# A change to a kernel

A Trainium2 kernel in raw Bass. Each change is traced through the code before it is run; then its result is given, and at the end why.

## The inputs

From the reference program:

~~~python
D_MODEL = 1024
BATCH = 1
SEQ = 1024
DEPTH = 1
DEC_BATCH = 8
DEC_SEQ = 4
PAST_LEN = 8192
PAGE_SIZE = 128
D_A = D_MODEL // 2
H_A = 4
DK = D_A // H_A
DV = D_A // H_A
D_B = D_MODEL - D_A
POOL_WINDOWS = (2, 4, 8, 16)
POOL_GROUP = D_B // len(POOL_WINDOWS)
POOL_HIST = max(POOL_WINDOWS) - 1
D_MIX = D_A + D_B
D_IN = 4 * D_A + D_B
CHUNK = 64
N_EXPERTS = 32
TOP_K = 4
D_FF = 1024
SWIGLU_LIMIT = 7.0
SWIGLU_ALPHA = 1.702
EPS = 1e-6
kernel_name = "hymba_hgrn2_pool_moe_adaln_step"
_drawn_inputs = setup_inputs
def setup_inputs(seed: int = 0) -> dict:
    key = jax.random.key(seed)
    ks = jax.random.split(key, 24)
    f32 = jnp.float32
    nrm = lambda k, shp, s: jax.random.normal(k, shp, f32) * s
    return {
        "x_prompt": nrm(ks[0], (BATCH, SEQ, D_MODEL), 1.0),
        "x_sample": nrm(ks[1], (DEC_BATCH, DEC_SEQ, D_MODEL), 1.0),
        "state_hgrn": nrm(ks[2], (DEPTH, DEC_BATCH, H_A, DK, DV), 0.5),
        "state_pool": nrm(ks[3], (DEPTH, DEC_BATCH, POOL_HIST, D_B), 1.0),
        "c_prompt": nrm(ks[4], (BATCH, D_MODEL), 1.0),
        "c_sample": nrm(ks[5], (DEC_BATCH, D_MODEL), 1.0),
        "w_ada": nrm(ks[6], (DEPTH, D_MODEL, 6 * D_MODEL), 0.5 * D_MODEL ** -0.5),
        "b_ada": nrm(ks[7], (DEPTH, 6 * D_MODEL), 0.02),
        "norm1": 1.0 + nrm(ks[8], (DEPTH, D_MODEL), 0.02),
        "norm2": 1.0 + nrm(ks[9], (DEPTH, D_MODEL), 0.02),
        "w_in": nrm(ks[10], (DEPTH, D_MODEL, D_IN), D_MODEL ** -0.5),
        "lower_bounds": nrm(ks[11], (DEPTH + 1, D_A), 0.5),
        "hgrn_norm": 1.0 + nrm(ks[12], (DEPTH, H_A, DV), 0.02),
        "w_pool": nrm(ks[13], (DEPTH, len(POOL_WINDOWS), POOL_GROUP, POOL_GROUP), POOL_GROUP ** -0.5),
        "pool_scale": 1.0 + nrm(ks[14], (DEPTH, D_B), 0.1),
        "w_out": nrm(ks[15], (DEPTH, D_MIX, D_MODEL), D_MIX ** -0.5),
        "w_router": nrm(ks[16], (DEPTH, D_MODEL, N_EXPERTS), D_MODEL ** -0.5),
        "b_router": nrm(ks[17], (DEPTH, N_EXPERTS), 0.01),
        "w_gu": nrm(ks[18], (DEPTH, N_EXPERTS, D_MODEL, 2 * D_FF), D_MODEL ** -0.5),
        "b_gu": nrm(ks[19], (DEPTH, N_EXPERTS, 2 * D_FF), 0.02),
        "w_down": nrm(ks[20], (DEPTH, N_EXPERTS, D_FF, D_MODEL), D_FF ** -0.5),
        "b_down": nrm(ks[21], (DEPTH, N_EXPERTS, D_MODEL), 0.02),
        "final_norm": 1.0 + nrm(ks[22], (D_MODEL,), 0.02),
    }
def setup_inputs(seed=0):
    import zlib
    import numpy as np
    out = dict(_drawn_inputs(seed))
    spreads = {}
    factors = {'norm1': 3.156,
     'norm2': 3.0,
     'hgrn_norm': 5.531,
     'b_router': 20.056,
     'b_gu': 8.0,
     'b_down': 42.403,
     'final_norm': 7.897}
    for name, (base, spread) in spreads.items():
        noise = np.random.default_rng([zlib.crc32(name.encode()), seed]).standard_normal(out[name].shape)
        drawn = base * np.exp(spread * noise) if base else spread * noise
        out[name] = __import__('jax').numpy.asarray(drawn.astype(out[name].dtype))
    for name, factor in factors.items():
        out[name] = (out[name] * factor).astype(out[name].dtype)
    return out
~~~

## The kernel

This version passes the check below. Parts that the changes do not touch are left out, as marked.

~~~python
from contextlib import ExitStack
import concourse.bass as bass
from concourse import mybir
F32 = mybir.dt.float32
F32R = mybir.dt.float32r
I32 = mybir.dt.int32
U32 = mybir.dt.uint32
ALU = mybir.AluOpType
ACT = mybir.ActivationFunctionType
AX = mybir.AxisListType.X
P = 128
D = 1024
KT = D // P
H = 4
HW = H * P
D_IN = 4 * HW + HW
WINDOWS = (2, 4, 8, 16)
HIST = max(WINDOWS) - 1
NTOK = 1024
NB, TS = 8, 4
NS = NB * TS
TILES = NTOK // P
NT = NTOK + NS
NC = 1 + NB
MODS = 6
SH1, SC1, G1, SH2, SC2, G2 = range(MODS)
E = 32
TOPK = 4
FF = 1024
# ... lines 30 to 32 left out
EPS = 1e-6
# ... lines 34 to 36 left out
REGION = 12 * ITEM
SLOTS = E * REGION
GROUP, BLOCK = 4, 24
ITEMS = -(-(E + NT * TOPK // ITEM) // BLOCK) * BLOCK
ROWS = NT + P
# ... lines 42 to 44 left out
class Signals(dict):
    def __init__(self, nc, phase):
        super().__init__()
        self.nc, self.phase = nc, phase
    def __missing__(self, name):
        self[name] = self.nc.alloc_semaphore(f"{self.phase}_{name}")
        return self[name]
    def clear(self):
        self.nc.clear_and_free_semaphores(list(self.values()))
# ... lines 54 to 153 stand in the diff
        def sb(name, shape, dt=F32):
            return ctx.enter_context(nc.sbuf_tensor(name, shape, dt))
        pdense, ident = keep["pdense"], keep["ident"]
        w_in = sb("w_in", [P, KT, D_IN])
        w_out = sb("w_out", [P, KT, D])
        w_pool = sb("w_pool", [P, H, P])
        w_rt = sb("w_rt", [P, KT, E])
# ... lines 161 to 167 stand in the diff
        oml = sb("oml", [P, H])
        eps = sb("eps", [P, 1])
# ... lines 170 to 174 left out
        seqmask = sb("seqmask", [NS, NB])
# ... lines 176 to 179 left out
        RAMP = max(WINDOWS)
        icnt = sb("icnt", [P, H, RAMP])
        x = sb("x", [P, D])
        xr = sb("xr", [P, D])
        h = sb("h", [P, D])
        h2 = sb("h2", [P, D])
        hT = sb("hT", [P, KT * P])
        f, q, k, lf, b, eb, kend, dk = (sb(n, [P, HW]) for n in ("f", "q", "k", "lf", "b", "eb", "kend", "dk"))
        sgf, sgq, qb = f, q, q
        v, gs = sb("v", [P, HW]), sb("gs", [P, HW])
        lev = [sb(f"lev{i}", [P, HW]) for i in range(2)]
        A = sb("A", [P, HW])
        S = sb("S", [P, HW])
        kT = dk
        o = kend
        wd = lf
        vx = sb("vx", [P, H, HIST + P])
        pw1 = sb("pw1", [P, H * NB * (HIST + TS - 1)])
        pw2 = sb("pw2", [P, (H - 1) * (HIST + P - 3)])
# ... lines 199 to 211 left out
        slotc = sb("slotc", [P, TOPK], I32)
        entry = sb("entry", [P, TOPK, 3], I32)
        im = {n: f[:, j * E:(j + 1) * E] for j, n in enumerate(("m", "t", "cum", "le", "lem", "hot"))}
        ic = sb("ic", [P, 16])
        tab_f = sb("tab_f", [ITEMS + 2, 3], I32)
        region0 = sb("region0", [P, E])
        iota_pi = sb("iota_pi", [P, 1], I32)
# ... lines 219 to 224 stand in the diff
        NBH = NB * H
        S0 = flat_in[:, 0:NBH * P].rearrange("p (b h v) -> p b h v", b=NB, h=H)
        Vz = flat_in[0:NS, NBH * P:2 * NBH * P].rearrange("p (b n) -> p b n", b=NB)
        Qz = flat_in[:, 2 * NBH * P:2 * NBH * P + H * NB * NS]
        hist = flat_in[0:NB * HIST, 3 * NBH * P:3 * NBH * P + HW]
        NV = H * NB * (HIST + TS)
        vxs = mul1[:, 0:NV].rearrange("p (h b t) -> p h b t", h=H, b=NB)
        vtc = mul1[:, NV:NV + H * NS]
        lvl_ps = (L0, L1)
        block = ctx.enter_context(nc.Block())
        mod = scratch["mod"]
# ... lines 236 to 258 stand in the diff
                sp.dma_start(xr[:, :], a["x_prompt"][0, bass.ds(t * P, P), :]).then_inc(s["xr_in"], 16)
            def store(t):
                sp.wait_ge(s["x1"], t + 1)
                sp.dma_start(scratch["x1"][bass.ds(t * P, P), :], xr[:, :]).then_inc(s["x1_out"], 16)
                sp.wait_ge(s["h2"], 2 * t + 2)
                sp.dma_start(scratch["h2"][bass.ds(t * P, P), :], h2[:, :]).then_inc(s["h2_out"], 16)
# ... lines 265 to 276 stand in the diff
                    sp.dma_start(dst[j * TS:(j + 1) * TS, :], mod[1 + j:2 + j, m * D:(m + 1) * D].broadcast_to([TS, D])).then_inc(s["rows_n"], 16)
            sp.wait_ge(s["mul1_s"], 1)
            sp.dma_start(x[0:NS, :], a["x_sample"].rearrange("b t d -> (b t) d")).then_inc(s["x_in"], 16)
# ... lines 280 to 295 left out
            sp.dma_start(scratch["x1"][NTOK:NT, :], xr[0:NS, :]).then_inc(s["x1_out"], 16)
            sp.wait_ge(s["h2"], 2 * TILES + 2)
            sp.dma_start(scratch["h2"][NTOK:NT, :], h2[0:NS, :]).then_inc(s["h2_out"], 16)
            sp.wait_ge(s["S_s"], NBH)
            sp.dma_start(out["S_s"][0].rearrange("b h k v -> k b h v"), S0).then_inc(s["st_out"], 16)
            sp.wait_ge(s["items"], 1)
# ... lines 302 to 312 stand in the diff
                    for c in range(4):
                        kt = half * 4 + c
# ... lines 315 to 437 left out
            def tile(t, NT_next):
                transpose_h(t + 1, NT_next)
                for j in range(LV):
                    if j == 1 and not first_tile(t):
# ... lines 442 to 447 stand in the diff
                project_v(t + 1, NT_next)
# ... lines 449 to 455 left out
                if not first_tile(t):
# ... lines 457 to 465 stand in the diff
                project_fq(m, P)
# ... lines 467 to 499 left out
            route(t, T)
# ... lines 501 to 506 stand in the diff
                act.wait_ge(s["ss" + tag], done)
                act.activation(rs[0:T, col:col + 1], ss[0:T, col:col + 1], ACT.Sqrt, scale=1.0 / D, bias=eps[0:T, :]).then_inc(s["root" + tag], 1)
            def norm_in(t, T):
                act.wait_ge(s["x_in"], t * 16 + 16)
                norm(x[0:T, :], T, 0, t + 1, "1")
            def h_low(t, T):
                act.wait_ge(s["hT_ps"], 2 * t + 1)
                act.activation(hT[:, 0:4 * T], T0[:, 0:4 * T], ACT.Copy).then_inc(s["hT_lo"], 1)
            def levels(t, T, blocks):
# ... lines 516 to 521 stand in the diff
                act.activation(sgf[:, 0:n], X0[:, 0:n], ACT.Sigmoid).then_inc(s["sgf"], 1)
            def gate_q(t, T):
                n = H * T
                act.wait_ge(s["q_mm"], t + 1)
                act.activation(sgq[:, 0:n], X1[:, 0:n], ACT.Sigmoid).then_inc(s["sgq"], 1)
# ... lines 527 to 573 left out
            def h2_low(t, T):
                act.wait_ge(s["h2T_ps"], 2 * t + 1)
                act.activation(hT[:, 0:4 * T], T0[:, 0:4 * T], ACT.Copy).then_inc(s["h2T_lo"], 1)
            def tile(t, after, next_T):
                h_low(t + 1, next_T)
# ... lines 579 to 584 stand in the diff
                log_f(t + 1, next_T)
                o_cols(t, P)
                if next_T == P:
                    keep_v(t + 1)
# ... lines 589 to 594 stand in the diff
                if after:
                    norm_in(t + 2, after)
            def tile_end(t, next_T):
# ... lines 598 to 607 stand in the diff
            gate_q(0, P)
# ... lines 609 to 642 left out
            act.wait_ge(s["vrow_out"], 16 + 16 * NB)
        @block.vector
        def _(dve):
# ... lines 646 to 651 stand in the diff
                dve.wait_ge(s["r" + tag], done)
            def norm_in(t, T):
                invert(T, 0, 1, "1", t + 1)
                for half in range(2):
                    cut = slice(half * 512, (half + 1) * 512)
                    dve.scalar_tensor_tensor(out=h[0:T, cut], in0=x[0:T, cut], scalar=rs[0:T, 0:1], in1=mul1[0:T, cut], op0=ALU.mult, op1=ALU.mult).then_inc(s["h0"], 1)
# ... lines 658 to 676 left out
                dve.tensor_tensor(dk[:, 0:n].rearrange("p (g c) -> p g c", c=G), bg[:, :, G - 1:G].broadcast_to([P, n // G, G]), bg, ALU.subtract).then_inc(s["dk"], 1)
            def gate_g(t, T):
                dve.wait_ge(s["sgg"], t + 1)
                dve.tensor_tensor(gs[0:T, :], gs[0:T, :], X3[0:T, :], ALU.mult).then_inc(s["gs"], 1)
            def levels(t, T, blocks):
# ... lines 682 to 686 left out
                    dve.sem_inc(s["met"], 1)
# ... lines 688 to 691 left out
                for i, B in enumerate(blocks):
# ... lines 693 to 695 left out
                    dl, dr, _ = halves(lev[i % 2][:, 0:n], B)
                    dve.tensor_tensor(dl, border.broadcast_to(list(left.shape)), left, ALU.subtract)
                    dve.tensor_tensor(dr, right, border.broadcast_to(list(left.shape)), ALU.subtract).then_inc(s["dlev"], 1)
                    if i == 1:
# ... lines 700 to 707 stand in the diff
                    last = dve.scalar_tensor_tensor(out=S[:, m * P:(m + 1) * P], in0=S[:, m * P:(m + 1) * P], scalar=eb[:, (m + 1) * P - 1:(m + 1) * P],
                                                    in1=L1[:, m * P:(m + 1) * P], op0=ALU.mult, op1=ALU.add)
# ... lines 710 to 739 left out
                    dve.tensor_tensor(h2[0:T, cut], h2[0:T, cut], add2[0:T, cut], ALU.add).then_inc(s["h2"], 1)
# ... lines 741 to 749 left out
                dve.sem_inc(s["met"], 1)
# ... lines 751 to 793 left out
                dve.tensor_copy(slotc[0:T, :], slotf[0:T, :]).then_inc(s["slotc"], 1)
            def tile(t, next_T, next_G):
# ... lines 796 to 802 left out
                pool_scaled(t, P)
# ... lines 804 to 809 stand in the diff
                if not first_tile(t):
                    weigh(t - 1, P)
                    place(t - 1, P)
                gate_g(t + 1, next_T)
# ... lines 814 to 834 stand in the diff
            norm_in(1, P)
# ... lines 836 to 920 left out
            dve.tensor_tensor(ic[0:M, 8:9], ic[0:M, 8:9], ic[0:M, 9:10], ALU.subtract).then_inc(s["im1"], 1)
            dve.wait_ge(s["im1"], 9)
            dve.tensor_tensor(ic[0:M, 7:8], ic[0:M, 7:8], ic[0:M, 8:9], ALU.add).then_inc(s["im1"], 1)
            dve.wait_ge(s["im1"], 10)
# ... lines 925 to 1009 stand in the diff
                w = ap.rearrange("p (j two c) -> p j two c", two=2, c=B)
                return w[:, :, 0, :], w[:, :, 1, :]
# ... lines 1012 to 1017 left out
                    pool.tensor_tensor(r, r, halves(q[:, 0:n], B)[1], ALU.mult).then_inc(s["lev"], 1)
            def keys(t, T):
                pool.wait_ge(s["f"], t + 1)
                pool.sem_inc(s["met"], 1)
# ... lines 1022 to 1026 left out
                pool.tensor_tensor(qb[:, 0:n], q[:, 0:n], eb[:, 0:n], ALU.mult).then_inc(s["qb"], 1)
# ... lines 1028 to 1031 left out
                pool.tensor_tensor(kend[:, 0:n], k[:, 0:n], dk[:, 0:n], ALU.mult).then_inc(s["kend"], 1)
# ... lines 1033 to 1047 left out
                    pool.tensor_tensor(dst, c[:, :, :, sh:width], c[:, :, :, 0:nw], ALU.add).then_inc(s["win"], 1)
                    pool.wait_ge(s["win"], 4 * t + g + 1)
                    pool.sem_inc(s["met"], 1)
# ... lines 1051 to 1055 left out
                    pool.tensor_scalar(d_out, full, 1.0 / w, 0.0, ALU.mult, ALU.add).then_inc(s["mean"], 1)
# ... lines 1057 to 1062 left out
                pool.sem_inc(s["met"], 1)
# ... lines 1064 to 1066 left out
                pool.tensor_tensor(gs[0:T, :], gs[0:T, :], hnorm[0:T, :], ALU.mult).then_inc(s["gn"], 1)
            def list_slots(t, T):
                pool.wait_ge(s["slotc"], t + 1)
                pool.sem_inc(s["met"], 1)
# ... lines 1071 to 1073 left out
            def listed(t):
                pool.wait_ge(s["listed"], 64 * t + 64)
                pool.sem_inc(s["slotc_free"], 1)
            def tile(t, next_T):
# ... lines 1078 to 1086 left out
                if not first_tile(t):
                    list_slots(t - 1, P)
# ... lines 1089 to 1095 stand in the diff
            pool.memset(reset_s[:, :], 1.0)
            pool.memset(seqmask[:, :], 1.0)
            for m in masks:
# ... lines 1099 to 1106 stand in the diff
            pool.memset(reset_s[:, :].rearrange("p (g t) -> p g t", t=TS)[:, :, 0:1], 0.0)
            pool.affine_select(out=seqmask[:, :], in_=seqmask[:, :], compare_op=ALU.is_ge, fill=0.0,
                               base=0, pattern=[[-TS, NB]], channel_multiplier=1).then_inc(s["c0"], 1)
            pool.wait_ge(s["c0"], 2)
            pool.affine_select(out=seqmask[:, :], in_=seqmask[:, :], compare_op=ALU.is_ge, fill=0.0,
                               base=TS - 1, pattern=[[TS, NB]], channel_multiplier=-1)
# ... lines 1113 to 1117 left out
            for B, r in rights:
                last = pool.affine_select(out=r, in_=r, compare_op=ALU.is_ge, fill=0.0, base=0,
                                          pattern=[[-2 * B, P // (2 * B)], [0, B]], channel_multiplier=1)
            last.then_inc(s["c0"], 1)
            pool.wait_ge(s["c0"], 4)
            for B, r in rights:
                last = pool.affine_select(out=r, in_=r, compare_op=ALU.is_ge, fill=0.0, base=B - 1,
                                          pattern=[[2 * B, P // (2 * B)], [0, B]], channel_multiplier=-1)
# ... lines 1126 to 1137 left out
            for g, w in enumerate(WINDOWS):
                last = pool.tensor_scalar(icnt[:, g, :], wd[:, 0:RAMP], float(w), 1.0, ALU.min, ALU.mult)
            last.then_inc(s["cnt"], 1)
# ... lines 1141 to 1146 stand in the diff
            decay_k(0, P)
# ... lines 1148 to 1182 left out
        def sb(name, shape, dt=F32):
            return ctx.enter_context(nc.sbuf_tensor(name, shape, dt))
# ... lines 1185 to 1208 left out
        sig, pair = sb("sigm", [P, 512]), sb("pair", [P, FF])
# ... lines 1210 to 1215 left out
        py = [ps("py0"), ps("py1")]
        pt = [ps("pt0"), ps("pt1")]
        block = ctx.enter_context(nc.Block())
# ... lines 1219 to 1261 left out
        def _(sp):
            sp.dma_start(table[:, :], scratch["table"].rearrange("i c -> (i c)").unsqueeze(0)).then_inc(s["table"], 16)
            for half in range(2):
                sp.dma_start(raw[KT + DN - 1][half * E:(half + 1) * E, :, :].rearrange("e u n -> e (u n)"), a["b_gu"][0]).then_inc(s["b_in"], 16)
            sp.wait_ge(s["table"], 16)
            def load(e, c):
                if c < KT:
                    dst, src = raw[c][:, :, :].rearrange("p u n -> p (u n)"), gu_view[bass.ds(e, 1), c].rearrange("o p n -> (o p) n")
                else:
                    dst, src = raw[c][:, :, :], dn_view[bass.ds(e, 1), :, 2 * (c - KT):2 * (c - KT) + 2, :].rearrange("o p k n -> (o p) k n")
                sp.dma_start(dst, src).then_inc(s[f"raw{c}"], 16)
            e0 = field(sp, 0, 1, E - 1)
            for c in range(KT + DN):
                if c == KT + DN - 1:
                    sp.wait_ge(s["bgu"], 1)
                load(e0, c)
            def reload(i, e_next, c):
                if c < KT:
                    wait_used(sp, i, FREED[c] - 1)
                else:
                    wait_used(sp, i, GU + 2 * (c - KT) + 1)
                load(e_next, c)
            def item(i):
                e_next = field(sp, i + 1, 1, E - 1)
                for c in range(RING // 2):
                    reload(i, e_next, c)
                with sp.If(field(sp, i + 1, 0, IDLE) < IDLE):
                    for c in range(RING // 2, KT + DN):
                        reload(i, e_next, c)
            each_item(sp, item)
# ... lines 1292 to 1302 left out
                pool.sem_inc(s["met"], 1)
# ... lines 1304 to 1310 left out
                pool.sem_inc(s["met"], 1)
# ... lines 1312 to 1325 left out
                pool.sem_inc(s["met"], 1)
# ... lines 1327 to 1333 left out
                    pool.sem_inc(s["met"], 1)
# ... lines 1335 to 1338 left out
                pool.sem_inc(s["met"], 1)
# ... lines 1340 to 1344 left out
                    pool.sem_inc(s["met"], 1)
# ... lines 1346 to 1369 left out
                pe.sem_inc(s["met"], 1)
# ... lines 1371 to 1420 left out
                        pe.sem_inc(s["met"], 1)
# ... lines 1422 to 1638 left out
def combination(nc, a, scratch, out, keep):
    s = Signals(nc, "cmb")
    with ExitStack() as ctx:
        def sb(name, shape, dt=F32):
            return ctx.enter_context(nc.sbuf_tensor(name, shape, dt))
        pdense, ident = keep["pdense"], keep["ident"]
        ALL = TILES + 1
        gate2, gate2_s, fnorm = sb("gate2", [P, D]), sb("gate2_s", [NS, D]), sb("fnorm", [P, D])
        bdown = sb("bdown", [E, D])
        eps = sb("epsc", [P, 1])
        pT = sb("pT", [E, ALL, P])
        acc = [sb(f"acc{t}", [P, D]) for t in range(ALL)]
# ... lines 1651 to 1656 left out
        block = ctx.enter_context(nc.Block())
        tiles = [(t, NS if t == TILES else P) for t in range(ALL)]
        @block.sync
        def _(sp):
            sp.dma_start(bdown[:, :], a["b_down"][0]).then_inc(s["bdown"], 16)
            for t, T in tiles:
                sp.dma_start(acc[t][0:T, :], scratch["acc"][t * P:t * P + T, :]).then_inc(s[f"acc{t}"], 16)
                sp.dma_start(x1[t][0:T, :], scratch["x1"][t * P:t * P + T, :]).then_inc(s[f"x1{t}"], 16)
        @block.tensor
        def _(pe):
            for t, T in tiles:
                last = pe.transpose(ppT[t // 4][0:E, t % 4 * P:t % 4 * P + T], pdense[0:T, t, :], ident[0:T, 0:T])
                if t % 4 == 3 or t == TILES:
                    last.then_inc(s["pT_ps"], 1)
            pe.wait_ge(s["bdown"], 16)
            for t, T in tiles:
                pe.wait_ge(s["pT"], t // 4 + 1)
                if t >= 2:
                    pe.wait_ge(s["biased"], t - 1)
                for c in range(2):
                    last = pe.matmul(pb[t % 2][c][0:T, :], pT[:, t, 0:T], bdown[:, c * 512:(c + 1) * 512], start=True, stop=True)
                last.then_inc(s["bias"], 1)
        @block.scalar
        def _(act):
            act.dma_start(gate2[:, :], scratch["mod"][0:1, G2 * D:].broadcast_to([P, D])).then_inc(s["rows"], 16)
            act.dma_start(fnorm[:, :], a["final_norm"].unsqueeze(0).broadcast_to([P, D])).then_inc(s["rows"], 16)
            for j in range(NB):
                act.dma_start(gate2_s[j * TS:(j + 1) * TS, :], scratch["mod"][1 + j:2 + j, G2 * D:].broadcast_to([TS, D])).then_inc(s["rows_s"], 16)
            for j in range(3):
                act.wait_ge(s["pT_ps"], j + 1)
                n = 4 if j < 2 else 1
                T = P if j < 2 else NS
                act.activation(pT[:, 4 * j:4 * j + n, 0:T], ppT[j][0:E, 0:n * T].rearrange("e (t c) -> e t c", t=n), ACT.Copy).then_inc(s["pT"], 1)
            act.wait_ge(s["epsc"], 1)
            for t, T in tiles:
                act.wait_ge(s["sum"], t + 1)
                act.activation(sq[0:T, :], acc[t][0:T, :], ACT.Square, accum_out=ss[0:T, t:t + 1]).then_inc(s["ss"], 1)
                act.wait_ge(s["ss"], t + 1)
                act.activation(r[0:T, t:t + 1], ss[0:T, t:t + 1], ACT.Sqrt, scale=1.0 / D, bias=eps[0:T, :]).then_inc(s["root"], 1)
        @block.gpsimd
        def _(pool):
            for t, T in tiles:
                pool.wait_ge(s["res"], t + 1)
                dst = out["y_s"].rearrange("b t d -> (b t) d") if t == TILES else out["y_p"][0, t * P:(t + 1) * P, :]
                pool.dma_start(dst, res[t % 3][0:T, :]).then_inc(s[f"out{t % 3}"], 16)
            for j in range(3):
                pool.wait_ge(s[f"out{j}"], 16 * (ALL // 3))
# ... lines 1704 to 1735 left out
def build(nc, a, out):
    def dram(name, shape, dt=F32):
        return nc.dram_tensor(name, shape, dt, kind="Internal").ap()
    scratch = {
# ... lines 1740 to 1746 left out
    with ExitStack() as ctx:
        keep = {
# ... lines 1749 to 1755 stand in the diff
OUTPUTS = {
    "y_p": (1, NTOK, D), "y_s": (NB, TS, D), "S_p": (1, 1, H, P, P), "H_p": (1, 1, HIST, HW),
# ... lines 1758 to 1772 left out
~~~

## The check

Each version is built for the chip and then run in the instruction-level simulator with its race detector on. The run must end, and the outputs must be finite and agree with the reference within bounds. A version can fail by a data race, a semaphore race, a deadlock, NaN or inf, wrong values, a read of memory that it has not written, or a refusal by the build. The simulator fills memory that was never written with NaN and refuses most reads of bytes that still belong to an earlier tile.

## Change 1, to the kernel above

~~~diff
--- before.py
+++ after.py
@@ -54,100 +54,6 @@
         self.nc.all_engine_barrier()
 def first_tile(t):
     return isinstance(t, int) and t == 0
-def modulation(nc, a, scratch):
-    NP = MODS * D // 512
-    BUF = 3
-    s = Signals(nc, "ada")
-    with ExitStack() as ctx:
-        def sb(name, shape, dt=F32):
-            return ctx.enter_context(nc.sbuf_tensor(name, shape, dt))
-        wada = [sb(f"wada{j}", [P, KT, 512]) for j in range(BUF)]
-        bada = [sb(f"bada{j}", [NC, 512]) for j in range(BUF)]
-        modt = [sb(f"modt{j}", [NC, 512]) for j in range(BUF)]
-        c9 = sb("c9", [NC, D])
-        sig = sb("sig", [NC, D])
-        ident = sb("identa", [P, P])
-        cT = sb("cT", [P, KT * NC])
-        blank = sb("blank", [P, SLOTS // P, 3], I32)
-        zero = sb("zero", [P, D])
-        pt = ctx.enter_context(nc.psum_tensor("pt", [P, 512], F32))
-        pm = [ctx.enter_context(nc.psum_tensor(f"pm{j}", [P, 512], F32)) for j in range(BUF)]
-        w_view = a["w_ada"][0].rearrange("(k p) n -> p k n", p=P)
-        block = ctx.enter_context(nc.Block())
-        @block.sync
-        def _(sp):
-            sp.dma_start(c9[0:1, :], a["c_prompt"]).then_inc(s["c_in"], 16)
-            sp.dma_start(c9[1:NC, :], a["c_sample"]).then_inc(s["c_in"], 16)
-            with sp.Fori(0, NP // BUF) as i:
-                for j in range(BUF):
-                    sp.wait_ge(s[f"w_free{j}"], i + 1)
-                    sp.wait_ge(s[f"mod_free{j}"], i + 1)
-                    cols = bass.ds((i * BUF + j) * 512, 512)
-                    sp.dma_start(wada[j][:, :, :], w_view[:, :, cols]).then_inc(s[f"w_in{j}"], 16)
-                    sp.dma_start(bada[j][:, :], a["b_ada"][0:1, cols].broadcast_to([NC, 512])).then_inc(s[f"b_in{j}"], 16)
-            sp.wait_ge(s["zero"], 1)
-            for r in range(0, ROWS, P):
-                n = min(P, ROWS - r)
-                sp.dma_start(scratch["acc"][r:r + n, :], zero[0:n, :]).then_inc(s["zero_out"], 16)
-            sp.wait_ge(s["zero_out"], 16 * -(-ROWS // P))
-        @block.gpsimd
-        def _(pool):
-            pool.memset(ident[:, :], 0.0).then_inc(s["ident0"], 1)
-            pool.wait_ge(s["ident0"], 1)
-            pool.affine_select(out=ident[:, :], in_=ident[:, :], compare_op=ALU.not_equal, fill=1.0,
-                               base=0, pattern=[[-1, P]], channel_multiplier=1).then_inc(s["ident"], 1)
-            pool.memset(zero[:, :], 0.0).then_inc(s["zero"], 1)
-            pool.memset(blank[:, :, :], 0).then_inc(s["blank"], 1)
-            pool.wait_ge(s["blank"], 1)
-            pool.iota(blank[:, :, 1].rearrange("p (w t) -> p w t", t=P), [[0, SLOTS // P // P], [1, P]], base=NT, channel_multiplier=0).then_inc(s["blank"], 1)
-            pool.wait_ge(s["blank"], 2)
-            pool.dma_start(scratch["slots"].rearrange("(p n) c -> p n c", p=P), blank[:, :, :]).then_inc(s["list_out"], 16)
-            pool.wait_ge(s["list_out"], 16)
-        @block.tensor
-        def _(pe):
-            for j in range(BUF):
-                pe.sem_inc(s[f"w_free{j}"], 1)
-            pe.wait_ge(s["ident"], 1)
-            pe.wait_ge(s["c_silu"], 1)
-            for k in range(KT):
-                last = pe.transpose(pt[:, k * NC:(k + 1) * NC], sig[:, k * P:(k + 1) * P], ident[0:NC, 0:NC])
-            last.then_inc(s["cT_ps"], 1)
-            pe.wait_ge(s["cT"], 1)
-            with pe.Fori(0, NP // BUF) as i:
-                for j in range(BUF):
-                    pe.wait_ge(s[f"w_in{j}"], i * 16 + 16)
-                    pe.wait_ge(s[f"mod_free{j}"], i + 1)
-                    for k in range(KT):
-                        last = pe.matmul(pm[j][0:NC, :], cT[:, k * NC:(k + 1) * NC], wada[j][:, k, :],
-                                         start=(k == 0), stop=(k == KT - 1))
-                    last.then_inc(s[f"w_free{j}"], 1)
-        @block.scalar
-        def _(act):
-            act.wait_ge(s["c_in"], 32)
-            act.activation(sig[:, :], c9[:, :], ACT.Sigmoid).then_inc(s["c_sig"], 1)
-            with act.Fori(0, NP // BUF) as i:
-                for j in range(BUF):
-                    act.wait_ge(s[f"mod{j}"], i + 1)
-                    act.dma_start(scratch["mod"][:, bass.ds((i * BUF + j) * 512, 512)], modt[j][:, :]).then_inc(s[f"mod_out{j}"], 16)
-            for j in range(BUF):
-                act.wait_ge(s[f"mod_out{j}"], 16 * (NP // BUF) + 16)
-        @block.vector
-        def _(dve):
-            for j in range(BUF):
-                dve.sem_inc(s[f"mod_free{j}"], 1)
-                dve.sem_inc(s[f"mod_out{j}"], 16)
-            dve.wait_ge(s["c_sig"], 1)
-            dve.tensor_tensor(sig[:, :], sig[:, :], c9[:, :], ALU.mult).then_inc(s["c_silu"], 1)
-            dve.wait_ge(s["cT_ps"], 1)
-            dve.tensor_copy(cT[:, :], pt[:, 0:KT * NC]).then_inc(s["cT"], 1)
-            with dve.Fori(0, NP // BUF) as i:
-                for j in range(BUF):
-                    dve.wait_ge(s[f"w_free{j}"], i + 2)
-                    dve.wait_ge(s[f"b_in{j}"], i * 16 + 16)
-                    dve.wait_ge(s[f"mod_out{j}"], i * 16 + 16)
-                    dve.tensor_tensor(modt[j][:, :], pm[j][0:NC, :], bada[j][:, :], ALU.add).then_inc(s[f"mod{j}"], 1)
-                    dve.engine_nop().then_inc(s[f"mod_free{j}"], 1)
-    s.clear()
 def mixing(nc, a, scratch, out, keep):
     s = Signals(nc, "mix")
     with ExitStack() as ctx:
@@ -161,7 +67,7 @@
         mul1, add1, gate1, mul2, add2 = (sb(n, [P, D]) for n in ("mul1", "add1", "gate1", "mul2", "add2"))
         hnorm = sb("hnorm", [P, HW])
         b_rt = sb("b_rt", [P, E])
-        small = sb("small", [3 * H, P])
+        small = sb("small", [P, P])
         cols = sb("cols", [P, 3 * H])
         lbd = sb("lbd", [P, H])
         lb = sb("lb", [P, H])
@@ -219,6 +125,14 @@
         iota_p = sb("iota_p", [P, 1])
         ramp = sb("ramp", [P, RAMP], I32)
         junk = mixT
+        PANELS = [2 * m + half for m in (SC1, SH1, G1, SC2, SH2, G2) for half in range(2)]
+        FIRST = 4
+        wada = [w_out[:, 4 * j:4 * j + 4, :].rearrange("p k n -> p (k n)").rearrange("p (k n) -> p k n", k=KT) for j in range(2)]
+        bada = [gate1[0:NC, j * 512:(j + 1) * 512] for j in range(2)]
+        modt = [mul2[0:NC, j * 512:(j + 1) * 512] for j in range(2)]
+        cT = add2[:, 0:KT * 32].rearrange("p (k c) -> p k c", c=32)
+        blank = add2[:, KT * 32:KT * 32 + 3 * P].bitcast(I32).rearrange("p (t c) -> p t c", c=3)
+        c9, sig = hT[0:NC, :], xr[0:NC, :]
         T0, T1, L0, L1, X0, X1, X2, X3 = (ctx.enter_context(nc.psum_tensor(n, [P, 512], F32))
                                           for n in ("T0", "T1", "L0", "L1", "X0", "X1", "X2", "X3"))
         flat_in = w_in[:, :, :].rearrange("p k n -> p (k n)")
@@ -236,23 +150,31 @@
         adds = ((mul1, SC1), (add1, SH1), (gate1, G1), (mul2, SC2), (add2, SH2))
         @block.sync
         def _(sp):
-            sp.dma_start(small[0:2 * H, :], a["lower_bounds"].rearrange("r (h p) -> (r h) p", p=P)).then_inc(s["small_in"], 16)
-            sp.dma_start(small[2 * H:3 * H, :], a["pool_scale"].rearrange("o (h p) -> (o h) p", p=P)).then_inc(s["small_in"], 16)
-            sp.dma_start(x[:, :], a["norm1"].broadcast_to([P, D])).then_inc(s["rows_in"], 16)
-            sp.dma_start(h[:, :], a["norm2"].broadcast_to([P, D])).then_inc(s["rows_in"], 16)
-            for dst, m in adds:
-                sp.dma_start(dst[:, :], mod[0:1, m * D:(m + 1) * D].broadcast_to([P, D])).then_inc(s["rows_in"], 16)
-            sp.dma_start(hnorm[:, :], a["hgrn_norm"].rearrange("o h p -> o (h p)").broadcast_to([P, HW])).then_inc(s["rows_in"], 16)
-            sp.dma_start(b_rt[:, :], a["b_router"].broadcast_to([P, E])).then_inc(s["rows_in"], 16)
-            for j in (1, 0, 4, 2, 3):
-                sp.dma_start(w_in[:, :, j * HW:(j + 1) * HW],
-                             a["w_in"][0].rearrange("(k p) n -> p k n", p=P)[:, :, j * HW:(j + 1) * HW]).then_inc(s[f"w_in{j}"], 16)
-                if j == 1:
-                    sp.wait_ge(s["x_free"], 1)
-                    sp.dma_start(x[:, :], a["x_prompt"][0, 0:P, :]).then_inc(s["x_in"], 16)
-            sp.dma_start(w_out[:, :, :], a["w_out"][0].rearrange("(k p) n -> p k n", p=P)).then_inc(s["w_out"], 16)
+            w_in_view = a["w_in"][0].rearrange("(k p) n -> p k n", p=P)
+            ada_view = a["w_ada"][0].rearrange("(k p) n -> p k n", p=P)
+            def panel(p):
+                j, n = p % 2, PANELS[p]
+                if p >= 2:
+                    sp.wait_ge(s["ada_mm"], p - 1)
+                    sp.wait_ge(s["modt"], p - 1)
+                sp.dma_start(wada[j], ada_view[:, :, n * 512:(n + 1) * 512]).then_inc(s[f"ada_in{j}"], 16)
+                sp.dma_start(bada[j], a["b_ada"][0:1, n * 512:(n + 1) * 512].broadcast_to([NC, 512])).then_inc(s[f"ada_in{j}"], 16)
+            def load_in(j):
+                sp.dma_start(w_in[:, :, j * HW:(j + 1) * HW], w_in_view[:, :, j * HW:(j + 1) * HW]).then_inc(s[f"w_in{j}"], 16)
+            sp.dma_start(c9[0:1, :], a["c_prompt"]).then_inc(s["c_in"], 16)
+            sp.dma_start(c9[1:NC, :], a["c_sample"]).then_inc(s["c_in"], 16)
+            panel(0)
+            panel(1)
+            sp.dma_start(x[:, :], a["x_prompt"][0, 0:P, :]).then_inc(s["x_in"], 16)
+            load_in(1)
+            panel(2)
+            panel(3)
+            for j in (0, 4, 2, 3):
+                load_in(j)
             sp.dma_start(w_pool[:, :, :], a["w_pool"][0].rearrange("g c d -> c g d")).then_inc(s["w_pool"], 16)
             sp.dma_start(w_rt[:, :, :], a["w_router"][0].rearrange("(k p) n -> p k n", p=P)).then_inc(s["w_rt"], 16)
+            for p in range(FIRST, FIRST + 2):
+                panel(p)
             sp.wait_ge(s["h1"], 2)
             sp.dma_start(x[:, :], a["x_prompt"][0, P:2 * P, :]).then_inc(s["x_in"], 16)
             def residual(t):
@@ -265,12 +187,23 @@
                 sp.wait_ge(s["x1_out"], t * 16 + 16)
                 sp.sem_inc(s["met"], 1)
             residual(0)
+            for p in range(FIRST + 2, len(PANELS)):
+                panel(p)
+            sp.wait_ge(s["ada_mm"], len(PANELS))
+            sp.dma_start(w_out[:, :, :], a["w_out"][0].rearrange("(k p) n -> p k n", p=P)).then_inc(s["w_out"], 16)
+            sp.wait_ge(s["zero"], 1)
+            for r in range(0, ROWS, P):
+                n = min(P, ROWS - r)
+                sp.dma_start(scratch["acc"][r:r + n, :].rearrange("p (w c) -> p w c", c=P),
+                             small[0:n, :].unsqueeze(1).broadcast_to([n, KT, P])).then_inc(s["zero_out"], 16)
             with sp.Fori(0, TILES - 2) as t:
                 sp.wait_ge(s["h1"], 2 * t + 4)
                 sp.dma_start(x[:, :], a["x_prompt"][0, bass.ds(t * P + 2 * P, P), :]).then_inc(s["x_in"], 16)
                 store(t)
                 residual(t + 1)
             sp.wait_ge(s["h1"], 2 * TILES)
+            for j in range(2):
+                sp.wait_ge(s[f"mod_out{j}"], 16 * len(PANELS) // 2)
             sp.dma_start(x[0:NS, :], a["norm1"].broadcast_to([NS, D])).then_inc(s["rows_n"], 16)
             for dst, m in adds[:2]:
                 for j in range(NB):
@@ -302,11 +235,22 @@
             sp.dma_start(scratch["table"], tab_f[:, :]).then_inc(s["tab_out"], 16)
             sp.wait_ge(s["tab_out"], 16)
             sp.wait_ge(s["st_out"], 16 * 3)
+            sp.wait_ge(s["zero_out"], 16 * -(-ROWS // P))
             sp.wait_ge(s["x1_out"], 16 * (TILES + 1))
             sp.wait_ge(s["h2_out"], 16 * (TILES + 2))
         LV = len(BLOCKS) + 1
         @block.tensor
         def _(pe):
+            def ada(p):
+                j, bank = p % 2, (L0, L1)[p % 2] if p < FIRST else T1
+                pe.wait_ge(s[f"ada_in{j}"], 32 * (p // 2) + 32)
+                if p >= 2:
+                    pe.wait_ge(s["modt"], p - 1 if p <= FIRST else p)
+                for kt in range(KT):
+                    for g in range(4):
+                        last = pe.matmul(bank[g * 32:(g + 1) * 32, 0:P], cT[:, kt, :], wada[j][:, kt, g * P:(g + 1) * P],
+                                         start=(kt == 0), stop=(kt == KT - 1))
+                last.then_inc(s["ada_mm"], 1)
             def transpose_h(t, T):
                 for half, bank in enumerate((T0, T1)):
                     pe.wait_ge(s["h1"], 2 * t + half + 1)
@@ -442,6 +386,8 @@
                         pe.wait_ge(s["lg"], t)
                     level(t, P, j)
                     project_fq(j, NT_next)
+                    if first_tile(t):
+                        ada(FIRST + j)
                 transpose_k(t, P)
                 mix(t, P, LV)
                 pooling(t, P)
@@ -457,9 +403,16 @@
                     pe.wait_ge(s["rank_used"], t)
                 pe.wait_ge(s["S"], t + 2)
                 route(t, P)
-            pe.wait_ge(s["consts"], 1)
+            pe.wait_ge(s["ident"], 1)
+            pe.wait_ge(s["c_silu"], 1)
+            for kt in range(KT):
+                last = pe.transpose(T1[:, kt * NC:(kt + 1) * NC], sig[:, kt * P:(kt + 1) * P], ident[0:NC, 0:NC])
+            last.then_inc(s["cT_ps"], 1)
             pe.wait_ge(s["small_in"], 32)
-            pe.transpose(T0[:, 0:3 * H], small[:, :], ident[0:3 * H, 0:3 * H]).then_inc(s["cols_ps"], 1)
+            pe.transpose(T0[:, 0:3 * H], small[0:3 * H, :], ident[0:3 * H, 0:3 * H]).then_inc(s["cols_ps"], 1)
+            pe.wait_ge(s["cT"], 1)
+            for p in range(FIRST):
+                ada(p)
             pe.wait_ge(s["cols"], 1)
             transpose_h(0, P)
             for m in range(2 * H):
@@ -501,6 +454,14 @@
             rank(t, T)
         @block.scalar
         def _(act):
+            def store_mod(p):
+                j, n = p % 2, PANELS[p]
+                act.wait_ge(s["modt"], p + 1)
+                act.dma_start(scratch["mod"][:, n * 512:(n + 1) * 512], modt[j]).then_inc(s[f"mod_out{j}"], 16)
+            def load_row(dst, m, name):
+                for j in range(2):
+                    act.wait_ge(s[f"mod_out{j}"], 16 * (PANELS.index(2 * m) // 2 + 1))
+                act.dma_start(dst[:, :], mod[0:1, m * D:(m + 1) * D].broadcast_to([P, D])).then_inc(s[name], 16)
             def norm(src, T, col, done, tag):
                 act.activation(junk[0:T, :], src, ACT.Square,
                                accum_out=ss[0:T, col:col + 1]).then_inc(s["ss" + tag], 1)
@@ -516,6 +477,8 @@
                 for i in range(len(blocks)):
                     act.wait_ge(s["dlev"], t * (LV - 1) + i + 1)
                     act.activation(lev[i % 2][:, 0:H * T], lev[i % 2][:, 0:H * T], ACT.Exp).then_inc(s["elev"], 1)
+                    if first_tile(t) and i:
+                        store_mod(FIRST + i - 1)
             def gate_f(t, T):
                 n = H * T
                 act.wait_ge(s["f_mm"], t + 1)
@@ -579,6 +542,9 @@
                 levels(t, P, BLOCKS)
                 k_rows(t, P)
                 gate_f(t + 1, next_T)
+                if first_tile(t):
+                    store_mod(len(PANELS) - 2)
+                    store_mod(len(PANELS) - 1)
                 act.wait_ge(s["o_mm"], t + 1)
                 gate_q(t + 1, next_T)
                 norm_o(t, P)
@@ -589,6 +555,13 @@
                 else:
                     keep_v_sample(t + 1)
                 decays(t + 1, next_T)
+                if first_tile(t):
+                    for j in range(2):
+                        act.wait_ge(s[f"mod_out{j}"], 16 * len(PANELS) // 2)
+                    act.wait_ge(s["mul1"], 1)
+                    act.dma_start(h2[:, :], a["norm2"].broadcast_to([P, D])).then_inc(s["rows2"], 16)
+                    for dst, m in adds[2:]:
+                        load_row(dst, m, "rows2")
                 if not first_tile(t):
                     soften(t - 1, P)
                 norm_out(t, P)
@@ -598,10 +571,21 @@
                 keep_i(t + 1, next_T)
                 gate_g(t + 1, next_T)
                 h2_low(t, P)
+            act.dma_start(small[0:2 * H, :], a["lower_bounds"].rearrange("r (h p) -> (r h) p", p=P)).then_inc(s["small_in"], 16)
+            act.dma_start(small[2 * H:3 * H, :], a["pool_scale"].rearrange("o (h p) -> (o h) p", p=P)).then_inc(s["small_in"], 16)
+            act.dma_start(h2[:, :], a["norm1"].broadcast_to([P, D])).then_inc(s["rows_in"], 16)
+            act.dma_start(hnorm[:, :], a["hgrn_norm"].rearrange("o h p -> o (h p)").broadcast_to([P, HW])).then_inc(s["rows_in"], 16)
+            act.dma_start(b_rt[:, :], a["b_router"].broadcast_to([P, E])).then_inc(s["rows_in"], 16)
+            act.wait_ge(s["c_in"], 32)
+            act.activation(sig, c9, ACT.Sigmoid).then_inc(s["c_sig"], 1)
             act.wait_ge(s["lbd"], 1)
             act.activation(lb[:, :], lbd[:, :], ACT.Sigmoid).then_inc(s["lb"], 1)
-            act.wait_ge(s["consts"], 1)
+            act.wait_ge(s["eps"], 1)
             norm_in(0, P)
+            for p in range(FIRST):
+                store_mod(p)
+            for dst, m in adds[:2]:
+                load_row(dst, m, "rows_in")
             h_low(0, P)
             norm_in(1, P)
             gate_f(0, P)
@@ -646,6 +630,14 @@
             def halves(ap, B):
                 w = ap.rearrange("p (j two c) -> p j two c", two=2, c=B)
                 return w[:, :, 0, :], w[:, :, 1, :], w[:, :, 0, B - 1:B]
+            def modulate(p):
+                j, bank = p % 2, (L0, L1)[p % 2] if p < FIRST else T1
+                dve.wait_ge(s["ada_mm"], p + 1)
+                if p >= 2:
+                    dve.wait_ge(s[f"mod_out{j}"], 16 * (p // 2))
+                for g in range(4):
+                    last = dve.tensor_tensor(modt[j][:, g * P:(g + 1) * P], bank[g * 32:g * 32 + NC, 0:P], bada[j][:, g * P:(g + 1) * P], ALU.add)
+                last.then_inc(s["modt"], 1)
             def invert(T, c, n, tag, done):
                 dve.wait_ge(s["root" + tag], done)
                 dve.reciprocal(rs[0:T, c:c + n], rs[0:T, c:c + n]).then_inc(s["r" + tag], 1)
@@ -700,8 +692,12 @@
                         take(0)
                     if i >= 2:
                         take(i - 1)
+                    if first_tile(t):
+                        modulate(FIRST + i)
                 take(len(blocks) - 1)
                 take(len(blocks))
+                if first_tile(t):
+                    modulate(len(PANELS) - 1)
             def carry_state(t):
                 dve.wait_ge(s["S_mm"], t + 1)
                 for m in range(H):
@@ -804,6 +800,10 @@
                 decays(t + 1, next_T, next_G)
                 if not first_tile(t):
                     choose(t - 1, P)
+                else:
+                    dve.wait_ge(s["rows2"], 16 * 4)
+                    dve.scalar_tensor_tensor(out=mul2[:, :], in0=mul2[:, :], scalar=1.0, in1=h2[:, :], op0=ALU.add, op1=ALU.mult).then_inc(s["mul2"], 1)
+                    dve.wait_ge(s["mul2"], 1)
                 residual(t, P)
                 norm_out(t, P)
             def tile_end(t, next_T):
@@ -814,21 +814,28 @@
                 h2_high(t, P)
             dve.sem_inc(s["h2_out"], 16)
             dve.sem_inc(s["slotc_free"], 1)
-            dve.wait_ge(s["cnt"], 1)
-            dve.reciprocal(icnt[:, :, :], icnt[:, :, :]).then_inc(s["icnt_r"], 1)
-            dve.memset(eps[:, :], EPS)
+            dve.memset(cT[:, :, :], 0.0).then_inc(s["cT0"], 1)
+            dve.memset(eps[:, :], EPS).then_inc(s["eps"], 1)
             dve.memset(A[:, :], 0.0)
             dve.memset(S[:, :], 0.0).then_inc(s["S"], 1)
+            dve.wait_ge(s["c_sig"], 1)
+            dve.tensor_tensor(sig, sig, c9, ALU.mult).then_inc(s["c_silu"], 1)
+            dve.wait_ge(s["cT_ps"], 1)
+            dve.wait_ge(s["cT0"], 1)
+            dve.tensor_copy(cT[:, :, 0:NC], T1[:, 0:KT * NC].rearrange("p (k c) -> p k c", k=KT)).then_inc(s["cT"], 1)
             dve.wait_ge(s["cols_ps"], 1)
             dve.tensor_copy(cols[:, :], T0[:, 0:3 * H]).then_inc(s["cols"], 1)
             dve.wait_ge(s["cols"], 1)
             dve.tensor_tensor(lbd[:, :], cols[:, 0:H], cols[:, H:2 * H], ALU.subtract).then_inc(s["lbd"], 1)
             dve.wait_ge(s["lb"], 1)
             dve.tensor_scalar(oml[:, :], lb[:, :], -1.0, 1.0, ALU.mult, ALU.add)
-            dve.wait_ge(s["rows_in"], 16 * 9)
-            dve.scalar_tensor_tensor(out=mul1[:, :], in0=mul1[:, :], scalar=1.0, in1=x[:, :], op0=ALU.add, op1=ALU.mult)
-            dve.scalar_tensor_tensor(out=mul2[:, :], in0=mul2[:, :], scalar=1.0, in1=h[:, :], op0=ALU.add, op1=ALU.mult).then_inc(s["x_free"], 1)
-            dve.wait_ge(s["x_free"], 1)
+            dve.wait_ge(s["cnt"], 1)
+            dve.reciprocal(icnt[:, :, :], icnt[:, :, :]).then_inc(s["icnt_r"], 1)
+            for p in range(FIRST):
+                modulate(p)
+            dve.wait_ge(s["rows_in"], 16 * 5)
+            dve.scalar_tensor_tensor(out=mul1[:, :], in0=mul1[:, :], scalar=1.0, in1=h2[:, :], op0=ALU.add, op1=ALU.mult).then_inc(s["mul1"], 1)
+            dve.wait_ge(s["mul1"], 1)
             dve.wait_ge(s["consts"], 1)
             norm_in(0, P)
             h_high(0, P)
@@ -925,85 +932,6 @@
             dve.tensor_copy(tab_f[:, 0:1], ic[0:M, 7:8])
             dve.tensor_scalar(tab_f[:, 1:2], ic[0:M, 0:1], float(E - 1), None, ALU.min)
             dve.tensor_scalar(tab_f[:, 2:3], ic[0:M, 6:7], float(SLOTS - ITEM - TAIL), None, ALU.min).then_inc(s["items"], 1)
-        def pool_route(pool, t, T):
-            done = t + 1
-            pool.wait_ge(s["slotc"], done)
-            pool.sem_inc(s["met"], 1)
-            for c in range(TOPK):
-                pool.indirect_dma_start(scratch["slots"][:, :], bass.IndirectOffsetOnAxis(ap=slotc[0:T, c:c + 1], axis=0),
-                                        entry[0:T, c, :], None).then_inc(s["listed"], 16)
-        def pool_listed(pool, t):
-            pool.wait_ge(s["listed"], 64 * t + 64)
-            pool.sem_inc(s["slotc_free"], 1)
-        def pool_tile(pool, t, T, G, blocks, sample):
-            done = t + 1
-            n = H * T
-            if not first_tile(t):
-                pool_route(pool, t - 1, P)
-            pool.wait_ge(s["f"], done)
-            pool.sem_inc(s["met"], 1)
-            pool.tensor_scalar(k[:, 0:n], f[:, 0:n], -1.0, 1.0, ALU.mult, ALU.add).then_inc(s["k"], 1)
-            pool.wait_ge(s["q"], done)
-            pool.wait_ge(s["eb"], done)
-            pool.tensor_tensor(qb[:, 0:n], q[:, 0:n], eb[:, 0:n], ALU.mult).then_inc(s["qb"], 1)
-            pool.wait_ge(s["ek"], done)
-            pool.wait_ge(s["k"], done)
-            pool.tensor_tensor(kend[:, 0:n], k[:, 0:n], dk[:, 0:n], ALU.mult).then_inc(s["kend"], 1)
-            level = t * (LV - 1)
-            for i, B in enumerate(blocks):
-                pool.wait_ge(s["elev"], level + i + 1)
-                l, r, _ = halves(lev[i % 2][:, 0:n], B)
-                kl, _, _ = halves(k[:, 0:n], B)
-                _, qr, _ = halves(q[:, 0:n], B)
-                pool.tensor_tensor(l, l, kl, ALU.mult)
-                pool.tensor_tensor(r, r, qr, ALU.mult).then_inc(s["lev"], 1)
-            pool.wait_ge(s["vx"], done)
-            nb, tt = (NB, TS) if sample else (1, P)
-            src = vxs if sample else vx[:, :, :].unsqueeze(2)
-            bufs = (pw1, pw2)
-            groups = []
-            width = HIST + tt
-            cur = src
-            for g, w in enumerate(WINDOWS):
-                sh = w // 2
-                nw = width - sh
-                dst = bufs[g % 2][:, 0:(H - g) * nb * nw].rearrange("p (h b t) -> p h b t", b=nb, t=nw)
-                c = cur if g == 0 else cur[:, 1:]
-                if g:
-                    pool.wait_ge(s["win"], 4 * t + g)
-                pool.tensor_tensor(dst, c[:, :, :, sh:width], c[:, :, :, 0:nw], ALU.add).then_inc(s["win"], 1)
-                pool.wait_ge(s["win"], 4 * t + g + 1)
-                d_out = wd[:, g * T:(g + 1) * T].rearrange("p (b t) -> p b t", b=nb)
-                ic_v = icnt[:, g, 0:T].rearrange("p (b t) -> p b t", b=nb)
-                pool.tensor_tensor(d_out, dst[:, 0, :, nw - tt:nw], ic_v, ALU.mult).then_inc(s["mean"], 1)
-                cur, width = dst, nw
-            pool.wait_ge(s["mean"], 4 * t + 4)
-            pool.tensor_tensor(pw1[:, 0:n].rearrange("p (h b t) -> p h b t", h=H, b=nb), wd[:, 0:n].rearrange("p (h b t) -> p h b t", h=H, b=nb),
-                               src[:, :, :, HIST:HIST + tt], ALU.subtract).then_inc(s["pool_d"], 1)
-            if not sample:
-                pool.wait_ge(s["pool_d"], done)
-                pool.sem_inc(s["met"], 1)
-                for g, w in enumerate(WINDOWS):
-                    last = pool.memset(icnt[:, g, :], 1.0 / w)
-                last.then_inc(s["icnt"], 1)
-                pool.wait_ge(s["icnt"], done)
-            pool.wait_ge(s["gs"], done)
-            pool.tensor_tensor(gs[0:T, :], gs[0:T, :], hnorm[0:T, :], ALU.mult).then_inc(s["gn"], 1)
-            if sample:
-                pool.wait_ge(s["g_mm"], done)
-                pool.memset(Qz, 0.0).then_inc(s["Qz0"], 1)
-                pool.wait_ge(s["Qz0"], 1)
-                pool.wait_ge(s["qb"], done)
-                for j in range(NB):
-                    last = pool.tensor_copy(Qz.rearrange("p (h b t) -> p h b t", h=H, b=NB)[:, :, j, j * TS:(j + 1) * TS],
-                                            qb[:, 0:n].rearrange("p (h t) -> p h t", h=H)[:, :, j * TS:(j + 1) * TS])
-                last.then_inc(s["Qz"], 1)
-                pool.wait_ge(s["v"], done)
-                for j in range(NB):
-                    last = pool.tensor_scalar(Vz[:, j, :], v[0:NS, :], seqmask[:, j:j + 1], 0.0, ALU.mult, ALU.add)
-                last.then_inc(s["Vz"], 1)
-            if not first_tile(t):
-                pool_listed(pool, t - 1)
         @block.gpsimd
         def _(pool):
             def halves(ap, B):
@@ -1089,7 +1017,16 @@
                 gate_norm(t + 1, next_T)
                 if not first_tile(t):
                     listed(t - 1)
-            pool.memset(ident[:, :], 0.0)
+            pool.memset(ident[:, :], 0.0).then_inc(s["ident0"], 1)
+            pool.wait_ge(s["ident0"], 1)
+            pool.affine_select(out=ident[:, :], in_=ident[:, :], compare_op=ALU.not_equal, fill=1.0,
+                               base=0, pattern=[[-1, P]], channel_multiplier=1).then_inc(s["ident"], 1)
+            pool.memset(blank, 0).then_inc(s["blank"], 1)
+            pool.wait_ge(s["blank"], 1)
+            pool.iota(blank[:, :, 1], [[1, P]], base=NT, channel_multiplier=0).then_inc(s["blank"], 1)
+            pool.wait_ge(s["blank"], 2)
+            for w in range(SLOTS // P // P):
+                pool.dma_start(scratch["slots"].rearrange("(p w t) c -> p w t c", p=P, t=P)[:, w, :, :], blank).then_inc(s["list_out"], 16)
             pool.memset(ones[:, :], 1.0)
             pool.memset(tri[:, :], 1.0)
             pool.memset(reset[:, :], 1.0)
@@ -1099,8 +1036,6 @@
                 last = pool.memset(m[:, :], 0.0)
             last.then_inc(s["c0"], 1)
             pool.wait_ge(s["c0"], 1)
-            pool.affine_select(out=ident[:, :], in_=ident[:, :], compare_op=ALU.not_equal, fill=1.0,
-                               base=0, pattern=[[-1, P]], channel_multiplier=1)
             pool.affine_select(out=tri[:, :], in_=tri[:, :], compare_op=ALU.is_gt, fill=0.0,
                                base=0, pattern=[[1, P]], channel_multiplier=-1)
             pool.memset(reset[:, :].rearrange("p (h t) -> p h t", h=H)[:, :, 0:1], 0.0)
@@ -1141,6 +1076,9 @@
             pool.wait_ge(s["icnt_r"], 1)
             pool.engine_nop().then_inc(s["consts"], 1)
             pool.sem_inc(s["carried"], 1)
+            pool.wait_ge(s["list_out"], 16 * (SLOTS // P // P))
+            pool.wait_ge(s["cols"], 1)
+            pool.memset(small[:, :], 0.0).then_inc(s["zero"], 1)
             keys(0, P)
             windows(0, P, 1, vx[:, :, :].unsqueeze(2))
             carry(0)
@@ -1749,7 +1687,6 @@
             "pdense": ctx.enter_context(nc.sbuf_tensor("pdense", [P, TILES + 1, E], F32)),
             "ident": ctx.enter_context(nc.sbuf_tensor("ident", [P, P], F32)),
         }
-        modulation(nc, a, scratch)
         mixing(nc, a, scratch, out, keep)
         experts(nc, a, scratch, keep)
         combination(nc, a, scratch, out, keep)
~~~

### Trace

1. The hunks in order.
- `modulation` goes, with its buffers, semaphores, `blank` list and `acc` zeroing.
- `small` becomes [P, P].
- Aliases: `wada` in `w_out`, `bada` in `gate1`, `modt` in `mul2`, `cT` and `blank` in `add2`, `c9` in `hT`, `sig` in `xr`.
- SP: panels 0..11, new load order, `w_out` late, `acc` zeroed from `small`; waits on `mod_out` and `zero_out`.
- PE: `ada(p)` into L0/L1 for p < 4, then T1; prologue transposes of `sig`.
- ACT: `store_mod`, `load_row`, prologue loads, `rows2`.
- DVE: `modulate`, later `mul2`.
- Dead `pool_*` helpers go. Pool builds `ident` first, then `blank`, then zeroes `small`. `build` drops the call.

2. Shapes. `wada[j]` takes 4 x 1024 = 4096 floats, split as 8 x 512. `cT` takes columns 0..255 of `add2`, and `blank` columns 256..639 (3 x 128), so they are disjoint. `small` at [12, 128] already took 512 bytes on every partition, so nothing grows. The zero store pairs [n, 8, 128] with [n, 8, 128]; ROWS = 1184 gives ten stores, and the wait is 160.

3. Is `ada`'s output legal? Four accumulation groups interleave in one bank, each with `start=(kt == 0)`. They write 32 columns of `cT` to partitions 32g..32g+31, so each has its own quadrant. The Trainium skill's PSUM page says groups in different quadrants of one bank are independent, and `first_mm` clears only the quadrants written. `cT` is zeroed first: `dve.wait_ge(s["cT0"], 1)` precedes the copy, so columns 9..31 hold zeros.

4. Is `modulate` legal? It has one PSUM input at partition 32g and one SBUF input at partition 0. The skill's VectorE hang concerns two SBUF inputs in different quadrants, so this is at most a held instruction.

5. Panel buffers. Panel 2 waits `ada_mm` >= 1 and `modt` >= 1, so ada(0) has read `wada[0]` and modulate(0) has read `bada[0]`. Panel 11 waits 10 and 10, the counts after panel 9. The two DMAs of a panel share `ada_in{j}`, and PE waits 32, 64, 96, and so on. The next pair on that semaphore starts only after the previous total was consumed, so partial DMA counts cannot mislead.

6. `modt` buffers. modulate(2) waits `mod_out0` >= 16, modulate(10) waits 80 (p = 0, 2, 4, 6, 8), and modulate(11) waits `mod_out1` >= 80. Each store on a semaphore is therefore issued after the preceding one fully landed. `load_row` for SC1 asks 16, SH1 32, G1 48, SC2 64, SH2 80; both halves are covered. G2 is covered by the final waits of 96.

7. Prologue deadlock? PE needs `ident` (first on Pool) and `c_silu` (ACT's sigmoid, then DVE). `small_in` comes from ACT's first DMAs. DVE waits `cT_ps`, `cols_ps`, `lb` and `cnt`; Pool reaches `cnt` without waiting on DVE in printed lines. PE's ada(2) wants `modt` 1, which modulate(0) gives. modulate(2) wants store 0, which ACT issues after norm_in(0); that needs `x_in` (issued before panel 2) and `eps`. No printed cycle remains.

8. Tile 0. LV must be 8 for `ada(FIRST + j)` to cover panels 4..11; BLOCKS is in omitted lines, but the masks of a 128 tile halve seven times. DVE covers 4..10 in seven trips and 11 after. ACT stores 4..9 for i = 1..6, then 10 and 11.
First trip: modulate(4) waits for PE's level 0 and project_fq(0); `dlev` of that trip is already issued.
Middle trip i = 4: modulate(8) wants ada(8) and store 6, which ACT issued at i = 3 after modulate(6).
Last: modulate(11) wants store 9, issued at i = 6 after modulate(9).
Level i needs the bank freed by take(i - 2), done by the end of trip i - 1. The waits nest without a cycle.

9. T1. The prologue transposes of `sig` are read before `cT`, which PE awaits. ada(5) waits `modt` >= 5, so modulate(4) has read T1; the same holds through ada(11). ada(4) follows project_fq(0) of tile 1, which needs both halves of `hT`, so its wait should cover DVE's earlier T1 read; that wait is omitted.

10. After ada(11), does PE reuse T1 before modulate(11) has read it? `transpose_k`, `mix` and `pooling` follow at once, and no printed PE line waits `modt` >= 12. Their banks are in omitted lines, so the question stays unsettled. `route`'s T0/T1 use comes after norm_out, which follows `dve.wait_ge(s["rows2"], 16 * 4)`, hence after modulate(11).

11. L0/L1. ada(2) and ada(3) wait for modulate(0) and modulate(1). Level 0 follows `transpose_h(0)`, which waits `h1`, issued by DVE after modulate(3).

12. Other aliases. residual(0) overwrites `xr` after SP passed `ada_mm` >= 4 through panel 5, and PE read `sig` before. `hT` is overwritten after `h1`, after DVE read `c9`; ACT's own read is earlier through `c_sig`. `w_out` loads after `ada_mm` 12. `gate1`, `mul2` and `add2` are loaded after both `mod_out` reach 96.
`blank` in `add2`: Pool waits `list_out` in full before `keys(0, P)`, on which tile 0's levels and so `mod_out` depend. The slot contents (NT + t) match the old ones, and later indirect writes follow the same wait.

13. `h2` holds norm1, read by `mul1`. ACT waits `s["mul1"]` before loading norm2 there, and DVE waits all four `rows2`. `rows_in` is five DMAs against 16 * 5. norm_out writes `h2` after `mul2` was formed. ACT's dropped `consts` wait is replaced by `eps`, and PE's by `ident`; later users follow `h1`, which DVE issues after `consts`.

14. `small`: Pool waits `cols`, which follows PE's transpose, so the memset cannot overtake that read. SP waits `zero`. `x_free` and its wait go together. `acc` and `mod` are complete at the phase end through `zero_out` and `mod_out`.

15. No printed line shows a fault. The riskiest access is T1 after ada(11), which printed lines close only for `route` through `rows2`. The riskiest printed reuse is `modt` in `mul2`, closed by `dve.wait_ge(s[f"mod_out{j}"], 16 * (p // 2))` and ACT's wait for 96. The forecast is a pass, with the remaining risk a PSUM race in omitted bank use.

Verdict before the run: it passes the check (chance of passing: 67 in 100).

### Result

The version passed the check. It also gave the right result on a Trainium2 chip.

## Why change 1 passed

A near version failed with a data race:

~~~text
PsumBankConflict: PSUM bank conflict (core 0): PE WRITE(T1) and the earlier DVE READ(T1) both use PSUM bank 1, partitions 0-31, and nothing orders them: the earlier instruction is DVE instruction #11 and engine PE is only synchronized with DVE instructions through #6.
Prior Instruction I-2219 : DVE TensorTensor wait:S[mix_ada_mm]>=1 out=[dt.float32@mul2_set:[[1024, 9], [1, 128]]] in=[dt.float32@T1_set:[[512, 9], [1, 128]], dt.float32@gate1_set:[[1024, 9], [1, 128]]] op=AluOpType.add 
[cut]
~~~

From that version to this one:

~~~diff
--- before.py
+++ after.py
@@ -243,11 +243,11 @@
         def _(pe):
             def ada(p):
-                j, at = p % 2, p % 4 * P
+                j, bank = p % 2, (L0, L1)[p % 2] if p < FIRST else T1
                 pe.wait_ge(s[f"ada_in{j}"], 32 * (p // 2) + 32)
-                if p >= 4:
-                    pe.wait_ge(s["modt"], p - 3)
+                if p >= 2:
+                    pe.wait_ge(s["modt"], p - 1 if p <= FIRST else p)
                 for kt in range(KT):
                     for g in range(4):
-                        last = pe.matmul(T1[g * 32:(g + 1) * 32, at:at + P], cT[:, kt, :], wada[j][:, kt, g * P:(g + 1) * P],
+                        last = pe.matmul(bank[g * 32:(g + 1) * 32, 0:P], cT[:, kt, :], wada[j][:, kt, g * P:(g + 1) * P],
                                          start=(kt == 0), stop=(kt == KT - 1))
                 last.then_inc(s["ada_mm"], 1)
@@ -632,10 +632,10 @@
                 return w[:, :, 0, :], w[:, :, 1, :], w[:, :, 0, B - 1:B]
             def modulate(p):
-                j, at = p % 2, p % 4 * P
+                j, bank = p % 2, (L0, L1)[p % 2] if p < FIRST else T1
                 dve.wait_ge(s["ada_mm"], p + 1)
                 if p >= 2:
                     dve.wait_ge(s[f"mod_out{j}"], 16 * (p // 2))
                 for g in range(4):
-                    last = dve.tensor_tensor(modt[j][:, g * P:(g + 1) * P], T1[g * 32:g * 32 + NC, at:at + P], bada[j][:, g * P:(g + 1) * P], ALU.add)
+                    last = dve.tensor_tensor(modt[j][:, g * P:(g + 1) * P], bank[g * 32:g * 32 + NC, 0:P], bada[j][:, g * P:(g + 1) * P], ALU.add)
                 last.then_inc(s["modt"], 1)
             def invert(T, c, n, tag, done):
~~~

The change was most likely to break where PE writes a panel's PSUM result while DVE still reads another panel's.

The near version put every panel in T1, at columns `at = p % 4 * P`, and waited on `modt` only `if p >= 4`. Columns were disjoint, the bank was not. Its message shows a DVE add reading T1 at `wait:S[mix_ada_mm]>=1`, which fits `modulate(0)`, on partitions 0-31. The PE writer is not printed; it is likely `ada(1)`, which had no `modt` wait.

The rule is on the Trainium skill's PSUM page and in the message: two engines must not touch one bank and 32-partition quadrant at once, whatever the columns.

Here panels 0 and 1 go to L0 and L1. `pe.wait_ge(s["modt"], p - 1 if p <= FIRST else p)` gives 1 for ada(2) and 2 for ada(3), so each bank's read is over. ada(4) is the first panel in T1; from ada(5) on the wait is p, 5 up to 11, so the preceding T1 read has finished. T1's ordinary users before ada(4) and after ada(11) are ordered in lines not printed; the simulator's pass found no race there.

The trace in hindsight. Steps 9 and 11 decided it: the `modt` waits 1, 2 and then 5 to 11, recounted, put each panel's DVE read before the next panel's write to that bank; step 11's `h1` covers level 0 after panels 2 and 3. Step 8's LV of 8 rests on omitted BLOCKS, but 12 panels less FIRST = 4 need just that. Step 9's end (T1 before ada(4)) and step 10 (T1 after ada(11)) rested on left-out lines; the pass settles both for the simulator. The good chip result is evidence only for that run.

To carry over. When a change adds matmuls that another engine evacuates, check for each write that the last read of the same PSUM bank and quadrant is waited for; separate columns do not help.
